# A change to a kernel

A Trainium2 kernel in raw Bass. Each change is traced through the code before it is run; then its result is given, and at the end why.

## The inputs

From the reference program:

~~~python
D_MODEL = 1024
BATCH = 1
SEQ = 256
DEPTH = 2
DEC_BATCH = 8
DEC_SEQ = 8
PAST_LEN = 2048
PAGE_SIZE = 128
BRANCH_W = D_MODEL // 2
H_A = 4
DH_A = BRANCH_W // H_A
H_B = 4
DH_B = BRANCH_W // H_B
H_C = 4
DH_C = BRANCH_W // H_C
W_D = BRANCH_W
CONV_W = 3
N_BRANCH = 4
D_FF = 4 * D_MODEL
CHUNK = 64
ROPE_BASE = 10000.0
LN_EPS = 1e-5
NEG_BIG = -1e30
GATE_CLAMP = 1.0 - 1e-6
ALPHA = (2 * DEPTH) ** 0.25
BETA = (8 * DEPTH) ** -0.25
SPLIT_SIZES = (BRANCH_W,) * 4 + (H_A, H_A) + (BRANCH_W,) * 4 + (BRANCH_W,) * 4 + (BRANCH_W,) * 3
P_IN = 15 * BRANCH_W + 2 * H_A
kernel_name = 'hybrid_mlstm_ret_hgrn2_conv_step'
_drawn_inputs = setup_inputs
def setup_inputs(seed: int = 0) -> dict:
    key = jax.random.key(seed)
    ks = jax.random.split(key, 32)
    f32 = jnp.float32
    nrm = lambda k, s: jax.random.normal(k, s, f32)
    return {
        'x_prompt': nrm(ks[0], (BATCH, SEQ, D_MODEL)),
        'x_sample': nrm(ks[1], (DEC_BATCH, DEC_SEQ, D_MODEL)),
        'state_mlstm_C': 0.5 * nrm(ks[2], (DEPTH, DEC_BATCH, H_A, DH_A, DH_A)),
        'state_mlstm_n': 0.5 * nrm(ks[3], (DEPTH, DEC_BATCH, H_A, DH_A)),
        'state_mlstm_m': 2.0 + nrm(ks[4], (DEPTH, DEC_BATCH, H_A)),
        'state_ret': nrm(ks[5], (DEPTH, DEC_BATCH, H_B, DH_B, DH_B)),
        'state_hgrn': 0.5 * nrm(ks[6], (DEPTH, DEC_BATCH, H_C, DH_C, DH_C)),
        'state_conv': nrm(ks[7], (DEPTH, DEC_BATCH, CONV_W - 1, W_D)),
        'w_in': nrm(ks[8], (DEPTH, D_MODEL, P_IN)) * D_MODEL ** -0.5,
        'b_mlstm_gate': jnp.concatenate([0.1 * nrm(ks[9], (DEPTH, H_A)),
                                         jnp.linspace(3.0, 6.0, H_A, dtype=f32)[None, :] + 0.1 * nrm(ks[10], (DEPTH, H_A))], axis=-1),
        'norm_a': 1.0 + 0.05 * nrm(ks[11], (DEPTH, BRANCH_W)),
        'norm_b': 1.0 + 0.05 * nrm(ks[12], (DEPTH, BRANCH_W)),
        'norm_c': 1.0 + 0.05 * nrm(ks[13], (DEPTH, BRANCH_W)),
        'lb_c': 0.5 * nrm(ks[14], (DEPTH, H_C * DH_C)),
        'conv_w': nrm(ks[15], (DEPTH, CONV_W, W_D)) * CONV_W ** -0.5,
        'w_branch': nrm(ks[16], (DEPTH, N_BRANCH, BRANCH_W, D_MODEL)) * (BRANCH_W ** -0.5 * BETA),
        'w_gate': nrm(ks[17], (DEPTH, D_MODEL, N_BRANCH * D_MODEL)) * D_MODEL ** -0.5,
        'b_gate': 0.1 * nrm(ks[18], (DEPTH, N_BRANCH * D_MODEL)),
        'w_out': nrm(ks[19], (DEPTH, D_MODEL, D_MODEL)) * (D_MODEL ** -0.5 * BETA),
        'ln1_g': 1.0 + 0.05 * nrm(ks[20], (DEPTH, D_MODEL)),
        'ln1_b': 0.02 * nrm(ks[21], (DEPTH, D_MODEL)),
        'ln2_g': 1.0 + 0.05 * nrm(ks[22], (DEPTH, D_MODEL)),
        'ln2_b': 0.02 * nrm(ks[23], (DEPTH, D_MODEL)),
        'w_up': nrm(ks[24], (DEPTH, D_MODEL, D_FF)) * D_MODEL ** -0.5,
        'w_down': nrm(ks[25], (DEPTH, D_FF, D_MODEL)) * (D_FF ** -0.5 * BETA),
    }
def setup_inputs(seed=0):
    import zlib
    import numpy as np
    out = dict(_drawn_inputs(seed))
    spreads = {}
    factors = {'norm_a': 8.0, 'norm_b': 8.0, 'norm_c': 8.0, 'b_gate': 7.052}
    for name, (base, spread) in spreads.items():
        noise = np.random.default_rng([zlib.crc32(name.encode()), seed]).standard_normal(out[name].shape)
        drawn = base * np.exp(spread * noise) if base else spread * noise
        out[name] = __import__('jax').numpy.asarray(drawn.astype(out[name].dtype))
    for name, factor in factors.items():
        out[name] = (out[name] * factor).astype(out[name].dtype)
    return out
~~~

## The kernel

This version passes the check below. Parts that the changes do not touch are left out, as marked.

~~~python
from contextlib import ExitStack
import concourse.bass as bass
from concourse import mybir
ALU = mybir.AluOpType
ACT = mybir.ActivationFunctionType
F32 = mybir.dt.float32
F32R = mybir.dt.float32r
BF16 = mybir.dt.bfloat16
U32 = mybir.dt.uint32
P = 128
DEPTH, SEQ, NB, DS = 2, 256, 8, 8
NS = NB * DS
GROUPS = 4
NQ = NB // GROUPS
T = SEQ + NS
H = 4
DM = 1024
KD = DM // P
# ... lines 19 to 21 left out
EPS = 1e-5
CLAMP = 1.0 - 1e-6
# ... lines 24 to 30 stand in the diff
PN, PCW, PBG, PLN, PLB = 0, 12, 24, 56, 88
NPAR = 92
# ... lines 33 to 43 left out
SPLIT = 32
def slots_of_layer():
    s = []
    for kind in ("vC", "fC", "qC", "gC", "cD", "xD", "bD", "vA", "qA", "kA", "oA", "ifA"):
        s += [("in", kind, h) for h in range(1 if kind == "ifA" else H)]
    def mixed(n):
        for half in range(2):
# ... lines 51 to 55 left out
    for kind in ("vB", "qB", "kB", "gB"):
# ... lines 57 to 64 left out
SLOTS = slots_of_layer()
NSLOT = len(SLOTS)
IN_COL = {"ifA": 2048, "qA": 0, "kA": 512, "vA": 1024, "oA": 1536, "qB": 2056, "kB": 2568, "vB": 3080, "gB": 3592,
          "qC": 4104, "fC": 4616, "vC": 5128, "gC": 5640, "xD": 6152, "bD": 6664, "cD": 7176}
# ... lines 69 to 74 stand in the diff
        if kind == "br":
            t += [("br", a, b), ("br", a, b + 1)]
# ... lines 77 to 81 left out
def turns_values(i):
    return i > 0 and SLOTS[i - 1][0] == "in" and SLOTS[i - 1][1][0] == "v"
def sigmoids(tile):
    return tile[0] == "gate" or tile[0] == "in" and tile[1] in ("fC", "qC", "gC", "oA", "gB")
# ... lines 86 to 91 stand in the diff
    kind, a, _ = tile
    if kind == "vt":
# ... lines 94 to 101 stand in the diff
    full, rest = divmod(n, NTILE)
    per = sum(frees(t) == engine for t in LTILES)
    return full * per + sum(frees(t) == engine for t in LTILES[:rest])
def rounded(engine, n):
    return sum(hi_engine(c) == engine for c in range(n))
BEFORE = "before"
PHASES = {
    "c_log": (("act", BEFORE), ("dve", 0)),
    "c_first": (("act", BEFORE), ("dve", 0)),
    "c_level": (("pe", BEFORE), ("dve", 0), ("act", 1), ("dve", 0), ("dve", 2)),
# ... lines 112 to 118 stand in the diff
    "b_score": (("pe", ("b_rope", 0, 1)), ("dve", 0)),
    "numC": (("pe", ("fin", -1, 2)), ("act", 0), ("pe", ("fin", -1, 1)), ("act", (2, ("fin", -1, 3))), ("dve", ("fin", -1, 0))),
# ... lines 121 to 126 left out
    "finA": (("pe", (("a_sq", 0, 0), ("a_score", 0, 3))), ("dve", 0), ("act", (0, ("fin", -1, 3))), ("dve", 2)),
    "finB": (("pe", (("b_mean", 0, 2), ("num", 0, 4))), ("dve", 0), ("act", (0, ("fin", -1, 3))), ("dve", 2)),
# ... lines 129 to 135 stand in the diff
    return PHASES[stage if stage in PHASES else stage + n]
# ... lines 137 to 148 stand in the diff
        chain += [("b_rope", "B", h, last("gB") + 3), ("b_score", "B", h, 0), ("num", "B", h, 0),
                  ("b_mean", "B", h, 0), ("fin", "B", h, last("gB") + 1)]
    before = {index[("gate", "C", 0)]: "C", index[("br", "A", 0)]: "A", index[("br", "B", 0)]: "B"}
# ... lines 152 to 169 left out
def phase_counts():
    done = {"pe": 0, "act": 0, "dve": 0}
    chain_done = {e: -1 for e in done}
    at, table = {}, []
    for item in SCHEDULE:
# ... lines 175 to 177 left out
        _, stage, n, h = item
# ... lines 179 to 182 left out
        rows = []
        for j, (engine, refs) in enumerate(phases(stage, n)):
            waits = []
            for ref in refs if isinstance(refs, tuple) and not isinstance(refs[0], str) else (refs,):
                if ref == BEFORE:
                    waits += before
                elif isinstance(ref, int):
                    waits.append((rows[ref][0], rows[ref][2]))
# ... lines 191 to 195 left out
            rows.append((engine, waits, done[engine]))
# ... lines 197 to 202 left out
def stages_behind(i):
    found, at = [], None
    for item, rows in zip(SCHEDULE, PHASE_TABLE):
        if item[0] == "slot":
            at = item[1]
        elif at == i:
            found.append((*item[1:], rows))
    return found
# ... lines 211 to 217 stand in the diff
def mixer_end(n):
    return max(rows[-1][2] for item, rows in zip(SCHEDULE, PHASE_TABLE)
               if item[0] == "mix" and item[2] == n and item[1] in ("fin", "d_split"))
def tiles_in(i):
    kind, _, b = SLOTS[i]
# ... lines 223 to 225 left out
TILE_SLOT = slot_of_tile()
def ends_norm(i):
    return {("out", KD - 1, 0): 0, ("down", KD - 1, 3): 1}.get(SLOTS[i])
def norm_input(i):
    kind, a, b = SLOTS[i]
# ... lines 231 to 238 left out
    return (2 * KD - 5) * (q // 2) + (KD - 2) * (q % 2)
# ... lines 240 to 246 stand in the diff
SPREADS = 3
# ... lines 248 to 250 left out
def trunk(nc, w, x, cst, par, ifb, st, n0, m0, cb, y_out, sp_out, ss_out, n_out, m_out, c_out):
    with ExitStack() as ctx:
        def sb(name, shape, dt=F32, where=ctx):
            return where.enter_context(nc.sbuf_tensor(name, shape, dt))
        def sem(name):
# ... lines 256 to 264 stand in the diff
            za = sb("za", [P, 3, H, T], F32, early)
# ... lines 266 to 276 left out
        z12 = mix[:, :, :].rearrange("p (a h) t -> p a h t", a=2)
        gt = zc[:, 2, :, :]
        s0 = sb("s0", [P, 2, NB, P])
        ee = sb("ee", [P, SP4])
# ... lines 281 to 298 left out
        negb = sb("negb", [P, SP4], BF16)
# ... lines 300 to 305 left out
        m0s = sb("m0s", [H, DEPTH, NB])
        capr = sb("capr", [P, SP4], F32R)
# ... lines 308 to 313 stand in the diff
        gb = sb("gb", [P, 3, 2 * H])
# ... lines 315 to 318 left out
        xp = [ctx.enter_context(nc.psum_tensor(f"xp{i}", [P, 512], F32)) for i in range(5)]
        def c_(name, rows=P):
# ... lines 321 to 333 stand in the diff
        act_part = sem("act_part")
        dve_part = sem("dve_part")
# ... lines 336 to 341 stand in the diff
        ln_pair, ln_total, ln_added = sem("ln_pair"), sem("ln_total"), sem("ln_added")
        ln_block, ln_seen = sem("ln_block"), sem("ln_seen")
        up_fixed = sem("up_fixed")
        ln_mean, ln_shift, ln_shifted = sem("ln_mean"), sem("ln_shift"), sem("ln_shifted")
        ln_var, ln_rstd, ln_scaled, y_ready = sem("ln_var"), sem("ln_rstd"), sem("ln_scaled"), sem("y_ready")
# ... lines 347 to 352 stand in the diff
            return (za if n == "A" else zc)[:, 1, h, :]
        def v_of(n, h, tile):
            return (va if n == "A" else vc)[:, h, tile, :]
# ... lines 356 to 397 left out
        def _(sp):
            def early_weights(c, half):
                signal = raw_in[c] if half else raw_half[c]
                sp.dma_start(raw[:, c, HALVES[half], :], w[0, c, :, HALVES[half], :]).then_inc(signal, 16)
            early_weights(0, 0)
            for i in range(KD // 2):
                sp.dma_start(mix[:, 2 * i:2 * i + 2, :], x[:, 2 * i:2 * i + 2, :]).then_inc(x_in[i], 16)
                if i == 0:
# ... lines 406 to 421 stand in the diff
                    if layer == 0 and i == 1 + PARTS:
                        sp.dma_start(ee[:, :], cst[:, NCONST:NCONST + SP4]).then_inc(const_in, 16)
                        for dst, src in ((bif[:, :], ifb), (n0s[:, :, :, :], n0), (m0s[:, :, :], m0),
                                         (cbs[:, :, :, :, :], cb)):
                            sp.dma_start(dst, src).then_inc(small_in, 16)
                    if layer == 0 and i in (6, 7):
                        sp.dma_start(s0[:, i - 6, :, :], st[0, i - 6]).then_inc(s_in[i - 6], 16)
                    for stage, n, h, rows in stages_behind(i - 1):
                        if stage == "fin":
                            sp.wait_ge(mix_done["dve"], layer * PHASES_PER_LAYER["dve"] + rows[1][2])
                            j = state_of(n, h)
                            sp.dma_start(ss_out[layer, j], s0[:, j % 2, :, :]).then_inc(s_out, 16)
                            sp.dma_start(sp_out[layer, j], pst[:, j % 2, :]).then_inc(s_out, 16)
                            if n == "A" and h == H - 1:
                                sp.dma_start(n_out[layer], nou[:, :, :]).then_inc(small_out, 16)
                                sp.dma_start(m_out[layer], mou[:, :]).then_inc(small_out, 16)
                        if stage == "conv" and h == H - 1:
                            sp.wait_ge(mix_done["dve"], layer * PHASES_PER_LAYER["dve"] + rows[-1][2])
                            sp.dma_start(c_out[layer], cou[:, :, :, :]).then_inc(small_out, 16)
                    for stage, n, h, _ in stages_behind(i - 2):
                        j = layer * HEADS_PER_LAYER + state_of(n, h) + 2 if stage == "fin" else DEPTH * HEADS_PER_LAYER
                        if j < DEPTH * HEADS_PER_LAYER:
                            sp.wait_ge(s_out, 32 * (j - 1))
                            sp.dma_start(s0[:, j % 2, :, :],
                                         st[j // HEADS_PER_LAYER, j % HEADS_PER_LAYER]).then_inc(s_in[j % 2], 16)
            for m in range(KD):
                sp.wait_ge(y_ready, m + 1)
                sp.dma_start(y_out[:, m, :], mix[:, m, :]).then_inc(y_sent, 16)
            sp.wait_ge(y_sent, 16 * KD)
            sp.wait_ge(s_out, 32 * DEPTH * HEADS_PER_LAYER)
            sp.wait_ge(small_out, 16 * 3 * DEPTH)
        @block.gpsimd
        def _(pool):
# ... lines 455 to 457 left out
            def shift(q):
                pool.wait_ge(ln_shift, 2 * q + 2)
                pool.wait_ge(ln_seen, KD * (q + 1))
# ... lines 461 to 468 stand in the diff
                    pool.wait_ge(hi_done[hi_engine(c)], rounded(hi_engine(c), c + 1))
# ... lines 470 to 477 stand in the diff
            nc.scalar.preload_act_table_set("natural_log_exp_and_others")
            chain = [0]
            def link(ins):
                chain[0] += 1
                ins.then_inc(act_chain, 1)
                act.wait_ge(act_chain, chain[0])
# ... lines 484 to 493 stand in the diff
                kind, a, b = LTILES[i]
# ... lines 495 to 499 left out
                act.wait_ge(slot_done, layer * NSLOT + TILE_SLOT[i] + 1)
                free = tile_free["act"]
                if kind == "vt":
                    v = va if a == "vA" else vc
                    nc.scalar.activation(v[:, b, :, :], bank[:, 0:3 * P].rearrange("p (a c) -> p a c", a=3),
                                         ACT.Copy).then_inc(free, 1)
# ... lines 506 to 523 left out
                elif a in ("qA", "kA", "qB", "kB"):
                    dst = (q_of if a[0] == "q" else k_of)(a[1], b)
                    nc.scalar.activation(dst, ps, ACT.Copy, scale=KSCALE if a[0] == "k" else 1.0).then_inc(free, 1)
                else:
                    nc.scalar.activation(bd[:, b, :], ps, ACT.Copy).then_inc(free, 1)
            def evict_second(layer, i):
# ... lines 530 to 543 left out
                    nc.scalar.activation(gps[g % BANKS][:, 0:T], t, ACT.Exp, scale=-1.0).then_inc(act_part, 1)
                else:
# ... lines 546 to 552 stand in the diff
                    done(nc.scalar.activation(z12[:, 0, h, :], z12[:, 0, h, :], ACT.Exp))
                elif stage == "c_level":
                    hi = T if LEVELS[h:] and LEVELS[h] == DS // 2 else SEQ
                    z = z12[:, (h + 1) % 2, :, 0:hi]
                    done(nc.scalar.activation(z, z, ACT.Exp))
                elif stage == "c_last":
                    nc.scalar.activation(z12[:, 1, :, :], z12[:, 1, :, :], ACT.Exp)
                    nc.scalar.activation(queries(), sample_tokens(zc[:, 2, :, :]), ACT.Exp)
                    done(nc.scalar.activation(dec[:, :, :], zc[:, 2, :, SEQ + DS - 1:T:DS], ACT.Exp))
                elif stage == "a_gate":
# ... lines 563 to 569 stand in the diff
                elif stage == "a_score":
                    nc.scalar.activation(ee[:, 0:256], xp[0][:, 0:256], ACT.Exp, bias=gb[:, 0, h:h + 1])
# ... lines 572 to 589 left out
            def see_block(layer, which, m):
# ... lines 591 to 604 left out
                nc.scalar.activation(mix[:, m, :], around(m), ACT.Copy).then_inc(ln_seen, 1)
            def statistics(layer, which):
# ... lines 607 to 609 left out
                nc.scalar.activation(sq[:, :], xp[0][:, 0:T], ACT.Copy, scale=-1.0 / KD).then_inc(ln_shift, 1)
# ... lines 611 to 613 left out
            def normalize(layer):
                for m in range(KD):
# ... lines 616 to 618 left out
                                             bias=bias_of(layer, 1, m)).then_inc(y_ready, 1)
                        continue
# ... lines 621 to 627 stand in the diff
                nc.scalar.activation(whi[:, c, HALVES[half], :], raw[:, c, HALVES[half], :], ACT.Copy).then_inc(signal, 1)
            early_hi(0, 0)
            for k in range(KD):
                act.wait_ge(x_in[k // 2], 16)
                nc.scalar.activation(xh[:, k, 0:T], mix[:, k, :], ACT.Copy).then_inc(x_hi, 1)
                if k == 1:
# ... lines 634 to 641 stand in the diff
                for item, rows in zip(SCHEDULE, PHASE_TABLE):
                    if item[0] == "slot":
                        slot_i = item[1]
                        earlier = range(tile - tiles_in(slot_i - 1) if slot_i else 0, tile)
# ... lines 646 to 656 stand in the diff
                        if layer == 0 and slot_i == H - 1:
                            act.wait_ge(setup_lb, 1)
                            nc.scalar.activation(oml[:, 1, :], oml[:, 0, :], ACT.Exp).then_inc(setup_act, 1)
                            act.wait_ge(setup_dve, 1)
                        if layer == 0 and slot_i == 3 * H - 1:
                            act.wait_ge(setup_dve, 2)
# ... lines 663 to 679 left out
        def _(dve):
            V = nc.vector
            chain = [0]
            def link(ins):
                chain[0] += 1
                ins.then_inc(dve_chain, 1)
                dve.wait_ge(dve_chain, chain[0])
            V.memset(whi[:, SPARE, HALVES[0], :].bitcast(F32), 1.0).then_inc(spare_set, 1)
# ... lines 688 to 691 left out
            for k in range(KD):
                dve.wait_ge(x_hi, k + 1)
                V.tensor_tensor(xl[:, k, 0:T], mix[:, k, :], xh[:, k, 0:T].bitcast(F32), ALU.subtract).then_inc(x_lo, 1)
# ... lines 695 to 697 left out
            V.tensor_tensor(oml[:, 0, :], prm[:, 1, PLB:PLB + H], prm[:, 0, PLB:PLB + H], ALU.subtract).then_inc(setup_lb, 1)
# ... lines 699 to 701 left out
            V.memset(oml[:, 0, :], 1.0).then_inc(setup_dve, 1)
            dve.wait_ge(setup_dve, 1)
# ... lines 704 to 712 stand in the diff
                    return
# ... lines 714 to 723 left out
                    V.tensor_tensor(zc[:, 0 if a == "qC" else 3, b, :], gps[g % BANKS][:, 0:T], t,
                                    ALU.mult).then_inc(tile_free["dve"], 1)
            def evict(layer, i):
# ... lines 727 to 736 left out
                if kind == "up":
                    dve.wait_ge(slot_done, layer * NSLOT + TILE_SLOT[i] + 1)
                    link(V.tensor_copy(zg[:, g % BANKS, :], gps[g % BANKS][:, T:TG]))
                    link(V.scalar_tensor_tensor(out=ps, in0=sq[:, :], scalar=zg[:, g % BANKS, 0:1], in1=ps,
                                                op0=ALU.mult, op1=ALU.add))
# ... lines 742 to 748 stand in the diff
                    dve.wait_ge(act_part, act_parts[0])
                if kind == "up":
# ... lines 751 to 753 left out
                    V.tensor_tensor(al[:, a, :], ps, ah[:, a, :].bitcast(F32), ALU.subtract).then_inc(free, 1)
                elif kind == "gate":
                    j = KD * BRANCH[a] + b
                    link(V.tensor_scalar(ps, ps, prm[:, layer, PBG + j:PBG + j + 1], 0.0, ALU.add, ALU.min))
                    V.tensor_tensor(t, ps, t, ALU.subtract).then_inc(free, 1)
                elif kind == "br":
# ... lines 760 to 763 left out
                    if a != "B":
                        V.tensor_tensor(mix[:, b, :], ps, mix[:, b, :], ALU.add).then_inc(free, 1)
# ... lines 766 to 768 left out
                    V.tensor_tensor(al[:, b, :], ps, ah[:, b, :].bitcast(F32), ALU.subtract).then_inc(free, 1)
# ... lines 770 to 798 left out
            def take(level):
# ... lines 800 to 805 left out
                for tile, col in ((0, 0), (1, 256), (2, 384)):
                    rows, w_ = (NS, NS) if tile == 2 else (P, P)
# ... lines 808 to 819 left out
            def spread_values(n, h):
# ... lines 821 to 835 left out
                if n == "A":
                    V.tensor_copy(vw[:, :, P], ee[:, 255:384:128])
                return V.tensor_tensor(vm[:, :, :], v_of(n, h, 2).unsqueeze(1).to_broadcast([P, NQ, P]),
# ... lines 839 to 850 stand in the diff
                elif stage == "c_level" and k == 1:
# ... lines 852 to 874 left out
                elif stage == "a_cum":
                    b = xp[1][:, 0:12].rearrange("p (a c) -> p a c", a=3)
# ... lines 877 to 895 stand in the diff
                    link(V.tensor_scalar(capr[0:H, :], cap[:, :], -1.0, None, ALU.mult))
                    done(V.scalar_tensor_tensor(out=capr[SPLIT:SPLIT + H, :], in0=cap[:, :], scalar=-1.0,
# ... lines 898 to 938 left out
                elif stage == "fin":
# ... lines 940 to 945 left out
                    for g in range(GROUPS):
                        first, new = state_group(g)
                        each = NQ if n == "B" else 1
                        for b in range(0, NQ, each):
                            old = s0[:, j % 2, first + b:first + b + each, :]
                            keep = (1.0 - 2.0 ** (-5 - h)) ** DS if n == "B" else dec[:, h, first + b:first + b + 1]
# ... lines 952 to 1057 left out
            def normalize(layer):
                shifted_at = {}
                def shift(m):
                    chain[0] += 1
                    shifted_at[m] = chain[0]
                    V.scalar_tensor_tensor(out=mix[:, m, :], in0=xp[0][:, 0:T], scalar=-1.0 / KD, in1=mix[:, m, :],
                                           op0=ALU.mult, op1=ALU.add).then_inc(dve_chain, 1)
# ... lines 1065 to 1086 left out
            def low_part(layer, m):
                dve.wait_ge(x_hi, KD * (layer + 1) + m + 1)
                V.scalar_tensor_tensor(out=xl[:, m, 0:T], in0=spread(m), scalar=bias_of(layer, 1, m),
                                       in1=xh[:, m, 0:T].bitcast(F32), op0=ALU.add, op1=ALU.subtract).then_inc(x_lo, 1)
            act_parts = [0]
            dve.wait_ge(setup_pool, 1)
            for layer in range(DEPTH):
                tile = 0
                for item, rows in zip(SCHEDULE, PHASE_TABLE):
                    if item[0] == "slot":
                        slot_i = item[1]
                        earlier = range(tile - tiles_in(slot_i - 1) if slot_i else 0, tile)
# ... lines 1099 to 1105 stand in the diff
                                if n_free:
                                    dve.wait_ge(tile_free["dve"], n_free)
                            if LTILES[tile][0] == "br":
# ... lines 1109 to 1115 left out
                        if layer == 0 and slot_i == 2 * H - 1:
# ... lines 1117 to 1119 left out
                            for r in range(2):
                                rows, lo = slice(NS * r, NS * (r + 1)), NQ * r
# ... lines 1122 to 1133 stand in the diff
                            normalize(layer)
                        continue
# ... lines 1136 to 1143 left out
        def _(pe):
# ... lines 1145 to 1155 left out
            def low_part_ready(c, k):
                if k % HALF == 0:
                    pe.wait_ge(lo_done, 2 * c + 1 + k // HALF)
            def pair(layer, i, tile):
# ... lines 1160 to 1163 left out
                for k0 in range(0, KD, step):
                    if SLOTS[i][0] == "up" and k0 == KD - 2:
                        block_sums(layer)
# ... lines 1167 to 1173 stand in the diff
                                summed = LTILES.index(("br", "B", k))
# ... lines 1175 to 1180 left out
                        if k == KD - 1 and j == 0:
                            last.then_inc(slot_done, 1)
                if turns_values(i):
                    last = turn_values(layer, i, tile)
                last.then_inc(slot_done, 1)
            def turn_values(layer, i, tile):
# ... lines 1187 to 1190 left out
                return turn(bank, vf[:, SLOTS[i - 1][2] % 2, :])
# ... lines 1192 to 1198 stand in the diff
                    pair = Y_PAIR[a]
                    for j in range(2):
                        out = tile_bank(layer, tile + j)[:, 0:T]
                        low_part_ready(c, HALF * j)
# ... lines 1203 to 1209 stand in the diff
                else:
# ... lines 1211 to 1289 left out
            def phase(stage, n, h, k, layer, rows, done):
                if stage in ("c_level", "c_last"):
# ... lines 1292 to 1297 left out
                    for i in range(3 if h <= 1 else 2):
                        lo, w_ = TILES[i]
# ... lines 1300 to 1319 left out
                elif stage == "a_row":
                    for i in range(3):
                        nc.tensor.transpose(xp[2][0:H, i * P:(i + 1) * P], gb[:, i, 0:H], ident)
# ... lines 1323 to 1328 stand in the diff
                    done(M(xp[2][:, 0:384], sel[:, h, :], topr[:, :], start=True, stop=True, skip_group_check=True))
# ... lines 1330 to 1349 left out
                elif stage == "fin":
# ... lines 1351 to 1357 left out
                    for g in range(GROUPS):
                        rows = slice(32 * g, 32 * (g + 1))
# ... lines 1360 to 1367 left out
            for layer in range(DEPTH):
                tile = 0
                for item, rows in zip(SCHEDULE, PHASE_TABLE):
                    if item[0] == "slot":
                        slot_i = i = item[1]
# ... lines 1373 to 1394 left out
def constants():
# ... lines 1396 to 1400 left out
    def put(name, value, rows=P):
# ... lines 1402 to 1426 left out
    half = P // 2
# ... lines 1428 to 1432 left out
    scan = np.ones((P, T))
# ... lines 1434 to 1442 left out
def kernel(x_prompt, x_sample, state_mlstm_C, state_mlstm_n, state_mlstm_m, state_ret, state_hgrn, state_conv,
# ... lines 1444 to 1452 left out
    for layer in range(DEPTH):
        for i, (kind, p, q) in enumerate(SLOTS):
            if p == "ifA":
                src = np.zeros((DM, P), np.float32)
                src[:, 0:2 * H] = w_in[layer][:, IN_COL[p]:IN_COL[p] + 2 * H]
            elif kind == "in":
                src = w_in[layer][:, IN_COL[p] + q * P:IN_COL[p] + (q + 1) * P]
            elif kind == "gate":
                col = DM * BRANCH[p] + q * P
                src = w_gate[layer][:, col:col + P]
            elif kind == "br":
                src = w_branch[layer, BRANCH[p]][:, q * P:(q + 2) * P]
                w[layer, i] = src.reshape(H, P, 2, P).transpose(1, 2, 0, 3).reshape(P, KD, P)
                continue
            elif kind == "out":
                src = w_out[layer][:, p * P:(p + 1) * P]
            elif kind == "up":
                src = w_up[layer][:, p * P:(p + 1) * P]
            else:
                src = w_down[layer][q * DM:(q + 1) * DM, p * P:(p + 1) * P]
# ... lines 1473 to 1496 left out
    y, sp, ss, n, m, c = (np.asarray(r["out_" + name]) for name in outs)
    y = y.transpose(2, 1, 0).reshape(T, DM)
    ss = ss.transpose(0, 3, 1, 2, 4)
    sp = sp[:, None]
# ... lines 1501 to 1507 left out
~~~

## The check

Each version is built for the chip and then run in the instruction-level simulator with its race detector on. The run must end, and the outputs must be finite and agree with the reference within bounds. A version can fail by a data race, a semaphore race, a deadlock, NaN or inf, wrong values, a read of memory that it has not written, or a refusal by the build. The simulator fills memory that was never written with NaN and refuses most reads of bytes that still belong to an earlier tile. The race detector takes semaphore waits and drains, with what follows from them, as order. Queue order serves between TensorE's matmuls and transposes, except in the row-tile case below; on another engine it does not order a compute instruction's write after an earlier compute instruction's read, whatever the distance. It also counts as data races, when nothing orders them, two engines on one PSUM bank and 32-partition quadrant, reads included; two matmuls from different row tiles of one tiling mode into one bank and quadrant; and two Pool instructions in which different Q7 cores both read or both write the same 16 partitions, the cores being counted from each operand's start partition. A wait on an engine's compute instruction covers its earlier compute instructions. Most reads of SBUF or PSUM bytes last written under another tensor's name are refused, padding included.

## Change 1, to the kernel above

~~~diff
--- before.py
+++ after.py
@@ -24,7 +24,8 @@
 NEG = -1e30
 SP4 = 448
 TILES = ((0, P), (P, P), (SEQ, NS))
-RING = 3
+HIGHS = 4
+RAWS = 5
 PARTS = 4
 BANKS = 3
 LEVELS = (4, 8, 16, 32, 64)
@@ -69,6 +70,7 @@
 BRANCH = {"A": 0, "B": 1, "C": 2, "D": 3}
 Y_PAIR = {"C": 0, "A": 1, "B": 0, "D": 1}
 MIXERS = "CAB"
+LATE_SETUP = [SLOTS.index(("in", "vA", h)) for h in range(H)]
 def tiles_of_layer():
     t = []
     for i, (kind, a, b) in enumerate(SLOTS):
@@ -86,6 +88,9 @@
 def gates_before(n):
     full, rest = divmod(n, NTILE)
     return 4 * KD * full + sum(t[0] == "gate" for t in LTILES[:rest])
+def branches_before(n):
+    full, rest = divmod(n, NSLOT)
+    return 2 * KD * full + sum(s[0] == "br" for s in SLOTS[:rest])
 def crossed(i):
     return i > 0 and SLOTS[i][0] == SLOTS[i - 1][0] == "gate"
 def frees(tile):
@@ -94,8 +99,8 @@
         return "act"
     return "dve" if kind != "in" or a in ("fC", "qC", "gC", "gB", "xD") else "act"
 def hi_engine(c):
-    behind = SLOTS[(c - RING) % NSLOT]
-    return "dve" if c >= RING and sigmoids(behind) and behind[1] not in ("qC", "gC") else "act"
+    behind = SLOTS[(c - HIGHS) % NSLOT]
+    return "dve" if c >= HIGHS and sigmoids(behind) and behind[1] not in ("qC", "gC") else "act"
 LTILES = tiles_of_layer()
 NTILE = len(LTILES)
 def freed(engine, n):
@@ -112,7 +117,8 @@
     "c_last": (("pe", BEFORE), ("dve", 0), ("act", 1), ("dve", 0), ("dve", 2)),
     "a_gate": (("pe", BEFORE), ("dve", 0), ("act", 1), ("dve", 2)),
     "a_cum": (("pe", BEFORE), ("dve", 0)),
-    "a_row": (("pe", BEFORE), ("dve", 0)),
+    "a_row": (("pe", BEFORE), ("dve", 0), ("act", 0)),
+    "a_lift": (("dve", BEFORE),),
     "a_exp": (("act", BEFORE), ("dve", 0)),
     "a_score": (("pe", ("fin", -1, 1)), ("dve", 0), ("act", 0), ("dve", 2)),
     "b_rope": (("pe", ("fin", -1, 1)), ("dve", 0)),
@@ -129,7 +135,7 @@
     "conv": (("dve", BEFORE),),
     "d_split": (("dve", BEFORE),),
 }
-COST = {"c_log": 1, "c_first": 1, "c_level": 2, "c_last": 4, "a_gate": 1, "a_cum": 1, "a_row": 2, "a_exp": 1,
+COST = {"c_log": 1, "c_first": 1, "c_level": 2, "c_last": 4, "a_gate": 1, "a_cum": 1, "a_row": 1, "a_lift": 1, "a_exp": 1,
         "a_score": 2, "b_rope": 2, "b_score": 1, "numC": 1, "numA": 2, "a_sq": 1, "numB": 1, "b_mean": 1,
         "finC": 2, "finA": 1, "finB": 1}
 def phases(stage, n):
@@ -137,12 +143,12 @@
 def schedule_of_layer():
     index = {s: i for i, s in enumerate(SLOTS)}
     last = lambda kind: index[("in", kind, H - 1)]
-    chain = [("c_log", "C", h, last("fC") + 1) for h in range(2)]
+    chain = [("c_log", "C", h, last("fC")) for h in range(H)]
     chain += [("c_first", "C", h, last("qC") + 1) for h in range(H)]
     chain += [("c_level", "C", i, last("gC") + 2) for i in range(len(LEVELS) + 1)] + [("c_last", "C", 0, last("gC") + 1)]
     for h in range(H):
         chain += [("num", "C", h, 0), ("fin", "C", h, 0)]
-    chain += [("a_gate", "A", 0, index[("in", "ifA", 0)] + 1), ("a_cum", "A", 0, 0), ("a_row", "A", 0, 0), ("a_exp", "A", 0, 0)]
+    chain += [("a_gate", "A", 0, index[("in", "ifA", 0)] + 1), ("a_cum", "A", 0, 0), ("a_row", "A", 0, 0), ("a_lift", "A", 0, 0), ("a_exp", "A", 0, 0)]
     for h in range(H):
         chain += [("a_score", "A", h, 0), ("num", "A", h, 0), ("a_sq", "A", h, 0), ("fin", "A", h, 0)]
     for h in range(H):
@@ -211,7 +217,7 @@
 def last_tile_of(stage, n, h):
     if n == "D":
         return LTILES.index(("in", "bD", h) if stage == "conv" else ("br", "A", KD - 1))
-    name = {"c_log": ("in", "fC", 2 * h + 1), "c_first": ("in", "qC", h), "a_gate": ("in", "ifA", 0),
+    name = {"c_log": ("in", "fC", h), "c_first": ("in", "qC", h), "a_gate": ("in", "ifA", 0),
             "a_score": ("in", "kA", h), "b_rope": ("in", "kB", h), "num": ("vt", "v" + n, h),
             "fin": ("in", {"C": "gC", "A": "oA", "B": "gB"}[n], h)}.get(stage)
     return None if name is None else LTILES.index(name)
@@ -240,7 +246,7 @@
 HALF = KD // 2
 HALVES = (slice(0, HALF), slice(HALF, KD))
 EARLY = 2
-SPARE = RING - 1
+SPARE = HIGHS - 1
 WARM = 10
 TG = T + 2
 SHIFT_DVE = 5
@@ -256,9 +262,10 @@
             return ctx.enter_context(nc.semaphore(name))
         xh = sb("xh", [P, KD, TG], F32R)
         xl = sb("xl", [P, KD, TG], F32R)
-        raw = sb("raw", [P, RING, KD, P])
-        whi = sb("whi", [P, RING, KD, P], F32R)
-        wlo = sb("wlo", [P, RING, KD, P], F32R)
+        with ExitStack() as arriving:
+            raw = sb("raw", [P, RAWS, KD, P], F32, arriving)
+        low = sb("low", [P, RAWS, KD, P], F32R)
+        whi = sb("whi", [P, HIGHS, KD, P], F32R)
         with ExitStack() as early:
             zc = sb("zc", [P, 4, H, T], F32, early)
             vc = sb("vc", [P, H, 3, P], F32, early)
@@ -308,6 +315,7 @@
         topr = sb("topr", [P, 384], F32R)
         sel = sb("sel", [P, H, P], F32R)
         mou = sb("mou", [H, 1 + NB])
+        fence = sb("fence", [H, NS])
         cbs = sb("cbs", [P, DEPTH, H, NB, 2])
         cou = sb("cou", [P, H, 1 + NB, 2])
         iff = sb("iff", [P, 3, 2 * H])
@@ -321,13 +329,13 @@
             off, n = CONST_AT[name]
             return con[0:rows, off:off + n]
         ident = c_("ident")
-        cap = ee[0:H, :]
+        cap = xp[4][0:H, 0:SP4]
         top = kt[0:H, :, :].rearrange("p a c -> p (a c)")
         first_in, const_in, small_in = sem("first_in"), sem("const_in"), sem("small_in")
         x_in = [sem(f"x_in{i}") for i in range(KD // 2)]
         raw_half = [sem(f"raw_half{i}") for i in range(EARLY)]
         hi_half, spare_set, spare_used = sem("hi_half"), sem("spare_set"), sem("spare_used")
-        raw_in = [sem(f"raw_in{i}") for i in range(RING)]
+        raw_in = [sem(f"raw_in{i}") for i in range(RAWS)]
         lo_done, slot_done = sem("lo_done"), sem("slot_done")
         hi_done = {"act": sem("hi_done_act"), "dve": sem("hi_done_dve")}
         tile_free = {"act": sem("tile_free_act"), "dve": sem("tile_free_dve")}
@@ -336,6 +344,7 @@
         mix_done = {e: sem(f"mix_done_{e}") for e in ("pe", "act", "dve")}
         setup_dve, setup_act, setup_lb, setup_pool = sem("setup_dve"), sem("setup_act"), sem("setup_lb"), sem("setup_pool")
         x_hi, x_lo = sem("x_hi"), sem("x_lo")
+        branch_first = sem("branch_first")
         dve_chain, act_chain = sem("dve_chain"), sem("act_chain")
         gate_ready = sem("gate_ready")
         ln_half, ln_sqsum = sem("ln_half"), sem("ln_sqsum")
@@ -347,6 +356,8 @@
         s_out, small_out, y_sent = sem("s_out"), sem("small_out"), sem("y_sent")
         s_in = [sem("s_in0"), sem("s_in1")]
         block = ctx.enter_context(nc.Block())
+        def low_of(c):
+            return low[:, c % RAWS, :, :]
         def q_of(n, h):
             return (za if n == "A" else zc)[:, 0, h, :]
         def k_of(n, h):
@@ -406,16 +417,16 @@
                     early_weights(0, 1)
             early_weights(1, 0)
             early_weights(1, 1)
-            for c in range(EARLY, RING):
+            for c in range(EARLY, RAWS):
                 sp.dma_start(raw[:, c, :, :], w[0, c]).then_inc(raw_in[c], 16)
             sp.dma_start(ident, cst[:, 0:P]).then_inc(first_in, 16)
             sp.dma_start(prm[:, :, :], par).then_inc(first_in, 16)
             for layer in range(DEPTH):
                 for i in range(NSLOT):
-                    c = layer * NSLOT + i + RING
+                    c = layer * NSLOT + i + RAWS
                     if c < DEPTH * NSLOT:
-                        sp.wait_ge(lo_done, 2 * (c - RING + 1))
-                        sp.dma_start(raw[:, c % RING, :, :], w[c // NSLOT, c % NSLOT]).then_inc(raw_in[c % RING], 16)
+                        sp.wait_ge(slot_done, c - RAWS + 1)
+                        sp.dma_start(raw[:, c % RAWS, :, :], w[c // NSLOT, c % NSLOT]).then_inc(raw_in[c % RAWS], 16)
                     if layer == 0 and 1 <= i < 1 + PARTS:
                         part = slice(P + (i - 1) * (NCON - P) // PARTS, P + i * (NCON - P) // PARTS)
                         sp.dma_start(con[:, part], cst[:, part]).then_inc(const_in, 16)
@@ -461,8 +472,8 @@
                 for m in range(SHIFT_DVE, KD):
                     nc.gpsimd.tensor_tensor(mix[:, m, :], mix[:, m, :], sq[:, :], ALU.add).then_inc(ln_shifted, 1)
             for c in range(DEPTH * NSLOT):
-                if c >= RING and ends_norm((c - RING) % NSLOT) == 1:
-                    shift(2 * ((c - RING) // NSLOT) + 1)
+                if c >= HIGHS and ends_norm((c - HIGHS) % NSLOT) == 1:
+                    shift(2 * ((c - HIGHS) // NSLOT) + 1)
                 if c < EARLY:
                     pool.wait_ge(hi_half, c + 1)
                 else:
@@ -470,8 +481,8 @@
                 for half in HALVES:
                     if c < EARLY and half is HALVES[1]:
                         pool.wait_ge(hi_done["act"], c + 1)
-                    nc.gpsimd.tensor_tensor(wlo[:, c % RING, half, :], raw[:, c % RING, half, :],
-                                            whi[:, c % RING, half, :].bitcast(F32), ALU.subtract).then_inc(lo_done, 1)
+                    nc.gpsimd.tensor_tensor(low_of(c)[:, half, :], raw[:, c % RAWS, half, :],
+                                            whi[:, c % HIGHS, half, :].bitcast(F32), ALU.subtract).then_inc(lo_done, 1)
             shift(2 * DEPTH - 1)
         @block.scalar
         def _(act):
@@ -484,10 +495,10 @@
             def split_hi(c):
                 if c >= DEPTH * NSLOT or hi_engine(c) != "act":
                     return
-                act.wait_ge(raw_in[c % RING], 16 * (c // RING + 1))
-                if c >= RING:
-                    act.wait_ge(slot_done, c - RING + 1)
-                nc.scalar.activation(whi[:, c % RING, :, :], raw[:, c % RING, :, :],
+                act.wait_ge(raw_in[c % RAWS], 16 * (c // RAWS + 1))
+                if c >= HIGHS:
+                    act.wait_ge(slot_done, c - HIGHS + 1)
+                nc.scalar.activation(whi[:, c % HIGHS, :, :], raw[:, c % RAWS, :, :],
                                      ACT.Copy).then_inc(hi_done["act"], 1)
             def evict(layer, i):
                 g = layer * NTILE + i
@@ -546,7 +557,7 @@
                     nc.scalar.activation(t, t, ACT.Exp).then_inc(act_part, 1)
             def phase(stage, n, h, k, layer, done):
                 if stage == "c_log":
-                    z = z12[:, 0, 2 * h:2 * h + 2, :]
+                    z = z12[:, 0, h, :]
                     done(nc.scalar.activation(z, z, ACT.Ln, scale=-1.0, bias=1.0))
                 elif stage == "c_first":
                     nc.scalar.activation(z12[:, 1, h, :], z12[:, 0, h, :], ACT.Exp, scale=-1.0)
@@ -563,7 +574,13 @@
                     link(nc.scalar.activation(af[:, :, :], iff[:, :, H:2 * H], ACT.Abs))
                     link(nc.scalar.activation(af[:, :, :], af[:, :, :], ACT.Exp, scale=-1.0))
                     done(nc.scalar.activation(af[:, :, :], af[:, :, :], ACT.Ln, bias=1.0))
+                elif stage == "a_row":
+                    done(nc.scalar.activation(top[:, 0:T], xp[3][0:H, 0:T], ACT.Copy))
                 elif stage == "a_exp":
+                    if layer:
+                        act.wait_ge(small_out, 16 * 3 * layer)
+                    nc.scalar.activation(mou[:, 0:1], top[:, SEQ - 1:SEQ], ACT.Copy)
+                    link(nc.scalar.activation(mou[:, 1:1 + NB], top[:, SEQ + DS - 1:T:DS], ACT.Copy))
                     nc.scalar.activation(top[:, 0:T], top[:, 0:T], ACT.Exp, scale=-1.0)
                     link(nc.scalar.activation(top[:, T:384], top[:, T:384], ACT.Exp))
                     done(nc.scalar.activation(topr[0:H, :], top[:, :], ACT.Copy))
@@ -621,7 +638,7 @@
                     nc.scalar.activation(xh[:, m, 0:T], spread(m), ACT.Identity,
                                          bias=bias_of(layer, 1, m)).then_inc(x_hi, 1)
                     if m == WEIGHTS_BEHIND:
-                        split_hi(layer * NSLOT + NSLOT - 1 + RING)
+                        split_hi(layer * NSLOT + NSLOT - 1 + HIGHS)
             def early_hi(c, half):
                 act.wait_ge(raw_in[c] if half else raw_half[c], 16)
                 signal = hi_done["act"] if half else hi_half
@@ -634,8 +651,10 @@
                     early_hi(0, 1)
             early_hi(1, 0)
             early_hi(1, 1)
+            for c in range(EARLY, SPARE):
+                split_hi(c)
             act.wait_ge(spare_used, 1)
-            split_hi(2)
+            split_hi(SPARE)
             seconds = [0]
             for layer in range(DEPTH):
                 tile = 0
@@ -646,11 +665,11 @@
                         if not crossed(slot_i):
                             for i in earlier:
                                 evict_second(layer, i)
-                        if ends_norm(slot_i) != 1:
-                            split_hi(layer * NSLOT + slot_i + RING)
                         for _ in range(tiles_in(item[1])):
                             evict(layer, tile)
                             tile += 1
+                        if ends_norm(slot_i) != 1:
+                            split_hi(layer * NSLOT + slot_i + HIGHS)
                         if crossed(slot_i):
                             for i in earlier:
                                 evict_second(layer, i)
@@ -704,9 +723,9 @@
             def split_hi(c):
                 if c >= DEPTH * NSLOT or hi_engine(c) != "dve":
                     return
-                dve.wait_ge(raw_in[c % RING], 16 * (c // RING + 1))
-                dve.wait_ge(slot_done, c - RING + 1) if c >= RING else None
-                V.tensor_copy(whi[:, c % RING, :, :], raw[:, c % RING, :, :]).then_inc(hi_done["dve"], 1)
+                dve.wait_ge(raw_in[c % RAWS], 16 * (c // RAWS + 1))
+                dve.wait_ge(slot_done, c - HIGHS + 1) if c >= HIGHS else None
+                V.tensor_copy(whi[:, c % HIGHS, :, :], raw[:, c % RAWS, :, :]).then_inc(hi_done["dve"], 1)
             def evict_second(layer, i):
                 kind, a, b = LTILES[i]
                 if not sigmoids(LTILES[i]) or kind == "gate" or a == "oA":
@@ -742,7 +761,9 @@
                     if a == 0:
                         dve.wait_ge(ln_rstd, 2 * layer + 1)
                     V.tensor_tensor(ps, ps, rs[:, :], ALU.mult).then_inc(up_fixed, 1)
-                if kind == "br" or a == "xD":
+                if kind == "br" and b % 2 == 0:
+                    dve.wait_ge(branch_first, branches_before(layer * NSLOT + TILE_SLOT[i]) + 1)
+                elif kind == "br" or a == "xD":
                     dve.wait_ge(slot_done, layer * NSLOT + TILE_SLOT[i] + 1)
                 else:
                     act_parts[0] += 1
@@ -839,12 +860,13 @@
                                        mask.unsqueeze(2).to_broadcast([P, NQ, P]), ALU.mult)
             def phase(stage, n, h, k, layer, done):
                 if stage == "c_log":
-                    for hd in (2 * h, 2 * h + 1):
-                        last = V.tensor_tensor_scan(zc[:, 2, hd, :], c_("scan"), z12[:, 0, hd, :], 0.0, ALU.mult, ALU.add)
-                    link(last)
-                    b = zc[:, 2, 2 * h:2 * h + 2, :].rearrange("p h (b m) -> p h b m", m=4)
-                    z = z12[:, 0, 2 * h:2 * h + 2, :].rearrange("p h (b m) -> p h b m", m=4)
-                    done(V.tensor_tensor(z, b, b[:, :, :, 0:1].to_broadcast([P, 2, T // 4, 4]), ALU.subtract))
+                    keep = xp[0][:, 0:T]
+                    if h == 0:
+                        link(V.tensor_copy(keep, c_("scan")))
+                    link(V.tensor_tensor_scan(zc[:, 2, h, :], keep, z12[:, 0, h, :], 0.0, ALU.mult, ALU.add))
+                    b = zc[:, 2, h, :].rearrange("p (b m) -> p b m", m=4)
+                    z = z12[:, 0, h, :].rearrange("p (b m) -> p b m", m=4)
+                    done(V.tensor_tensor(z, b, b[:, :, 0:1].to_broadcast([P, T // 4, 4]), ALU.subtract))
                 elif stage == "c_first":
                     V.tensor_tensor(z12[:, 0, h, :], z12[:, 0, h, :], zc[:, 0, h, :], ALU.mult)
                     done(V.tensor_tensor(z12[:, 1, h, :], z12[:, 1, h, :], zc[:, 1, h, :], ALU.mult))
@@ -877,19 +899,14 @@
                     V.tensor_tensor(gb[:, :, 0:H], iff[:, :, 0:H], b, ALU.subtract)
                     done(V.tensor_copy(gb[:, :, H:2 * H], b))
                 elif stage == "a_row":
-                    link(V.tensor_copy(top[:, 0:T], xp[2][0:H, 0:T]))
-                    V.tensor_tensor_scan(cap[:, 0:SEQ], top[:, 0:SEQ], top[:, 0:SEQ], 0.0, ALU.max, ALU.max)
-                    for b in range(NB):
-                        src = top[:, SEQ + b * DS:SEQ + (b + 1) * DS]
-                        last = V.tensor_tensor_scan(cap[:, 384 + b * DS:384 + (b + 1) * DS], src, src, m0s[:, layer, b:b + 1],
-                                                    ALU.max, ALU.max)
-                    link(last)
-                    if layer:
-                        dve.wait_ge(small_out, 16 * 3 * layer)
-                    V.tensor_tensor(top[:, 0:SEQ], cap[:, 0:SEQ], xp[3][0:H, 0:SEQ], ALU.add)
-                    link(V.tensor_tensor(top[:, SEQ:T], cap[:, 384:SP4], xp[3][0:H, SEQ:T], ALU.add))
-                    V.tensor_copy(mou[:, 0:1], top[:, SEQ - 1:SEQ])
-                    V.tensor_copy(mou[:, 1:1 + NB], top[:, SEQ + DS - 1:T:DS])
+                    firsts = xp[2][0:H, SEQ:T:DS]
+                    link(V.tensor_tensor(firsts, firsts, m0s[:, layer, :], ALU.max))
+                    x = xp[2][0:H, 0:T]
+                    V.tensor_tensor_scan(cap[:, 0:SEQ], c_("scan", H)[:, 0:SEQ], x[:, 0:SEQ], 0.0, ALU.mult, ALU.max)
+                    done(V.tensor_tensor_scan(cap[:, 384:SP4], fence[:, :], x[:, SEQ:T], 0.0, ALU.min, ALU.max))
+                elif stage == "a_lift":
+                    V.tensor_tensor(top[:, 0:SEQ], cap[:, 0:SEQ], top[:, 0:SEQ], ALU.add)
+                    V.tensor_tensor(top[:, SEQ:T], cap[:, 384:SP4], top[:, SEQ:T], ALU.add)
                     V.tensor_tensor(per_seq(top[:, T:384]), m0s[:, layer, :].unsqueeze(2).to_broadcast([H, NB, DS]),
                                     per_seq(cap[:, 384:SP4]), ALU.subtract)
                     link(V.tensor_copy(cap[:, 256:384], cap[:, P:256]))
@@ -1099,7 +1116,7 @@
                         if not crossed(slot_i):
                             for i in earlier:
                                 evict_second(layer, i)
-                        split_hi(layer * NSLOT + slot_i + RING)
+                        split_hi(layer * NSLOT + slot_i + HIGHS)
                         for _ in range(tiles_in(item[1])):
                             if frees(LTILES[tile]) == "dve" and LTILES[tile][0] != "gate":
                                 n_free = freed("dve", layer * NTILE + tile)
@@ -1122,12 +1139,16 @@
                                 V.tensor_tensor(same[rows, :], c_("seqmask", NS)[:, lo:lo + NQ],
                                                 c_("seqmask", NS)[:, 4 + lo:4 + lo + NQ], ALU.add)
                                 V.tensor_tensor(fade[rows, :, :], each[:, :, lo:lo + NQ], each[:, :, 4 + lo:4 + lo + NQ], ALU.add)
-                            for r in range(P // SPLIT):
-                                rows = slice(SPLIT * r, SPLIT * (r + 1))
-                                V.tensor_copy(sel[rows, :, :], ident[rows, SPLIT * r:SPLIT * r + H]
-                                              .unsqueeze(2).to_broadcast([SPLIT, H, P]))
-                            V.tensor_copy(negb[:, :], ee[:, :]).then_inc(setup_dve, 1)
+                            V.tensor_scalar(fence[:, :], c_("scan", H)[:, SEQ:T], -0.5, 3.4e38, ALU.add, ALU.mult).then_inc(setup_dve, 1)
                             dve.wait_ge(setup_dve, 2)
+                        if layer == 0 and slot_i in LATE_SETUP:
+                            r = LATE_SETUP.index(slot_i)
+                            rows = slice(SPLIT * r, SPLIT * (r + 1))
+                            last = V.tensor_copy(sel[rows, :, :], ident[rows, SPLIT * r:SPLIT * r + H]
+                                                 .unsqueeze(2).to_broadcast([SPLIT, H, P]))
+                            if r == P // SPLIT - 1:
+                                last = V.tensor_copy(negb[:, :], ee[:, :])
+                            last.then_inc(setup_dve, 1)
                         if ends_norm(item[1]) is not None:
                             statistics(layer, ends_norm(item[1]))
                         if ends_norm(item[1]) == 1:
@@ -1167,7 +1188,7 @@
                     for j in range(2):
                         if k0 == 0:
                             out[j] = tile_bank(layer, tile - 1 + j)[:, 0:width]
-                        hi, lo = whi[:, (c - 1 + j) % RING], wlo[:, (c - 1 + j) % RING]
+                        hi, lo = whi[:, (c - 1 + j) % HIGHS], low_of(c - 1 + j)
                         low_part_ready(c - 1 + j, k0)
                         for k in range(k0, k0 + step):
                             if SLOTS[i][0] == "out":
@@ -1192,7 +1213,7 @@
             def slot(layer, i, tile):
                 c = layer * NSLOT + i
                 kind, a, b = SLOTS[i]
-                hi, lo = whi[:, c % RING], wlo[:, c % RING]
+                hi, lo = whi[:, c % HIGHS], low_of(c)
                 if kind == "br":
                     if b == 0:
                         pe.wait_ge(mix_done["dve"], layer * PHASES_PER_LAYER["dve"] + mixer_end(a))
@@ -1203,7 +1224,7 @@
                         for k in range(H):
                             last = dense(out, hi[:, 4 * j + k, :], lo[:, 4 * j + k, :], yh[:, pair, k, :],
                                          yl[:, pair, k, :], k == 0, k == H - 1)
-                    last.then_inc(slot_done, 1)
+                        last.then_inc(slot_done if j else branch_first, 1)
                     return
                 if kind == "down":
                     out = tile_bank(layer, tile)[:, 0:T] if b == 0 else gps[(layer * NTILE + tile) % BANKS][:, 0:T]
@@ -1323,6 +1344,8 @@
                         last = nc.tensor.transpose(xp[3][0:H, i * P:(i + 1) * P], gb[:, i, H:2 * H], ident)
                     done(last)
                 elif stage == "a_score":
+                    if layer == 0 and h == 0:
+                        pe.wait_ge(setup_dve, 2 + len(LATE_SETUP))
                     M(xp[0][:, 0:SP4], sel[:, h, :], capr[:, :], start=True, stop=False, skip_group_check=True)
                     M(xp[0][:, 0:SP4], idb[:, :], negb[:, :], start=False, stop=True, skip_group_check=True)
                     scores(xp[1], n, h)
~~~

### Trace

**Step 1. Hunks in order.**
- `RING` (3) becomes `HIGHS` = 4 (`whi`) and `RAWS` = 5 (`raw`, `low`). `LATE_SETUP` names the four vA slots.
- `branches_before`; `hi_engine` now looks 4 slots back.
- `a_row` gains an ACT row. New DVE stage `a_lift`. COST stays 2 in all.
- `c_log` runs one head at a time, from slot `last("fC")`; its tile is `fC, h`.
- `low` takes `raw`'s bytes; `wlo` goes. `fence` is new. `cap` moves from `ee` to `xp[4]`.
- SP waits on `slot_done` instead of `lo_done`. Pool writes `low_of(c)`.
- ACT: `split_hi` comes after `evict`; `a_row` copies `xp[3]` to `top`; `mou` moves to `a_exp`.
- DVE: `branch_first` wait, `keep` in `xp[0]`, new scans, `fence`, late `sel`/`negb`.
- PE: `low_of`, `branch_first`, wait for `setup_dve` 6.

**Step 2. Space and the alias.** The old three rings take 3·3·4096 = 36864 bytes per partition. The new ones take 5·4096 + 4·4096 = 36864. `fence` adds 256 bytes, so growth is small. `raw` is released by `with ExitStack() as arriving`, and `low`, equally large, is allocated next. Each slot is written by DMA as `raw`, read as `raw`, rewritten in place as `low`, then read by PE as `low`. No read meets the wrong name.

**Step 3. Can Pool overwrite `raw` before the high copy has read it?** For c ≥ 2 Pool first waits `hi_done[hi_engine(c)]` at `rounded(..., c + 1)`. For c = 0 and 1 the first half waits `hi_half` and the second waits `hi_done["act"]`. The Pool operation is elementwise over identical addresses. Closed by those waits.

**Step 4. Can the next DMA land too soon?** SP at i = 0 loads c = 5 into slot 0 after `slot_done` ≥ 1. PE reaches that increment only after `low_part_ready(0, ...)` has waited `lo_done` 1 and 2, so Pool and the high copy are behind it. At i = 10, c = 15 waits for `slot_done` 11, which covers slot 10. The last load, c = 2·NSLOT−1, waits 2·NSLOT−5. `raw_in[c % 5]` is awaited at 16·(c//5+1), and its next DMA starts only after slot c has finished, so no other increment can satisfy it.

**Step 5. `whi` reuse.** `split_hi(c)` waits `slot_done` ≥ c−3, covering the PE and Pool reads of slot c−4. Startup: ACT does 0 and 1 in halves, 2 in full, then 3 after `spare_used`; only `whi[:, 3]` holds the warm-up data. Slot 0 then asks for c = 4. Calls ascend, including the one inside `normalize` for NSLOT−1+4, so the per-engine counts match `rounded`.

**Step 6. Does moving ACT's split after evict stall PE?** At slot s ACT supplies c = s+4, while a PE pair needs at most s+2 when s is its first slot. Both waits at s are for `slot_done` s+1. Its load was issued at SP iteration s−1, after `slot_done` s. Pool's shift precedes c = last+4, and PE does not need that slot to finish the norm. No cycle here.

**Step 7. SP is now later; do its other loads close a cycle?** Constants go at i = 1..4 and `ee` at i = 5, after `slot_done` 6; DVE needs them at slot 7. State j+2 is loaded two slots behind fin j, after that slot's PE work. C heads cost 1+2 and others more, so fin j+2 appears to be well behind. The packing lines are left out.

**Step 8. Is `c_log` too early for its tile?** fC3 is slot 7, but `evict_second` for it runs while slot 8 is handled. If c_log 3 stood behind slot 7, ACT would wait for DVE's second eviction while DVE waited inside c_log 3. The four stages cost 1 each. The C chain costs 12+4+12 = 28 from slot 17 and reaches 45, exactly `ifA`+1, which fits one unit per slot. Then c_log falls at 7, 8, 9, 10, and even two per slot would be safe. The packing loop is unprinted, so this rests on the costs rather than a line.

**Step 9. `keep` in `xp[0]`.** Head 0 writes it and links; heads 1 to 3 reuse it. The scan reads one PSUM tensor and one SBUF tensor, as the Trainium skill's PSUM page requires. PE's next printed mixer use is behind a BEFORE wait in `c_level`. Layer 0's statistics on `xp[0]` precede layer 1's `c_log` through ACT's BEFORE row and `slot_done`.

**Step 10. New `a_row` arithmetic.** The eight first columns get max with `m0s`, linked. The prompt scan is max(scan·state, x) from 0, equal to the old running max if `scan` is 1 after column 0; its zeros are set in unprinted lines. `fence` is (0−0.5)·3.4e38 = −1.7e38 at a sequence start and +1.7e38 elsewhere. Thus max(min(fence, state), x) drops the old state at a start and keeps it after. Both scans read one SBUF and one PSUM operand. In `a_lift`, `cap` is always the only PSUM tensor input.

**Step 11. Order around `a_lift`.** PE writes `xp[2]` and `xp[3]` before its done. ACT touches `xp[3]`; DVE touches `xp[2]` and `xp[4]`. These are separate banks. `a_lift` needs both the ACT row and the DVE row. `chain_done` is kept per engine and `before` is a list, which points at both; the lines forming it are left out. A last-row-only list would leave the read of `cap` unordered.

**Step 12. `mou` and the removed wait.** DVE's `small_out` wait is gone; ACT has it in `a_exp` before writing `mou`. DVE's `a_exp` row waits for ACT, so later `nou` writes stay covered. The second `mou` copy is linked before `top` is overwritten. SP's wait on fin A reaches ACT through DVE.

**Step 13. Late setup.** `setup_dve` is 1, then 2 at slot 7 with `fence`, then 3 to 6 at the vA slots. PE waits for 6 before the first `sel`/`negb` read. DVE passes vA3 well before `a_score`. ACT's write to `ee` follows PE's `a_score` row. Whether an unprinted C stage writes `ee` before vA3 cannot be seen.

**Step 14. `branch_first`.** One increment per br slot, 16 per layer = 2·KD. The first slot waits 1 and layer 1's first waits 17. Even tiles match j = 0; odd ones keep `slot_done`. The two outputs are adjacent tiles.

**Step 15. Weighing.** No certain fault was met. The leftover risks are the race in step 11, the deadlock in step 8 and unseen users of `xp[4]` or `ee`. The riskiest new access is the in-place `low` over `raw`, closed by `pool.wait_ge(hi_done[hi_engine(c)], ...)` and `sp.wait_ge(slot_done, c - RAWS + 1)`. A pass is forecast.

Verdict before the run: it passes the check (chance of passing: 77 in 100).

### Result

The version passed the check. It also gave the right result on a Trainium2 chip.

## Why change 1 passed

A near version produced NaN or inf:

~~~text
NonfiniteError: fence has 256 nonfinite elements, 100%
~~~

From that version to this one:

~~~diff
--- before.py
+++ after.py
@@ -1140,5 +1140,5 @@
                                                 c_("seqmask", NS)[:, 4 + lo:4 + lo + NQ], ALU.add)
                                 V.tensor_tensor(fade[rows, :, :], each[:, :, lo:lo + NQ], each[:, :, 4 + lo:4 + lo + NQ], ALU.add)
-                            V.tensor_scalar(fence[:, :], c_("scan", H)[:, SEQ:T], -0.5, 6e38, ALU.add, ALU.mult).then_inc(setup_dve, 1)
+                            V.tensor_scalar(fence[:, :], c_("scan", H)[:, SEQ:T], -0.5, 3.4e38, ALU.add, ALU.mult).then_inc(setup_dve, 1)
                             dve.wait_ge(setup_dve, 2)
                         if layer == 0 and slot_i in LATE_SETUP:
~~~

The easiest place to break is the new `fence`, which separates the eight sequences inside one scan. It holds (`scan` − 0.5) times an immediate. A sequence start needs a very low value, so that `ALU.min` discards the old state and `ALU.max` then takes `x`. Every other column needs a very high value that leaves the state alone.

The line that keeps this right is `V.tensor_scalar(fence[:, :], c_("scan", H)[:, SEQ:T], -0.5, 3.4e38, ALU.add, ALU.mult)`. The largest finite fp32 number is about 3.403e38, so 3.4e38 is representable and the products are ±1.7e38, both finite.

The near version differs only in `6e38`. Its intended products, ±3e38, would also fit. The immediate itself does not: the Trainium skill says that an instruction immediate on the Vector engine is fp32, and 6e38 becomes infinity. Infinity times ±0.5 is infinite in every element. `fence` is `[H, NS]`, 4 × 64 = 256, which matches "256 nonfinite elements, 100%".

The deciding rule, an fp32 immediate, comes from the skill; the range is that of the format; the message names the buffer. What infinite fences would do to the scan's result is not run.

The trace in hindsight. The forecast was right. Step 10 decided it: "(0−0.5)·3.4e38 = −1.7e38" and +1.7e38 elsewhere are correct. It evaluated the products but did not ask whether the immediate fits fp32, which is what separates the near version. Recounted: 36864 bytes before and after, `slot_done` 2·NSLOT−5 for the last load, 28 units from slot 17 to 45, `setup_dve` 6, and 16 branch slots.

Step 8 rested on the unprinted packing loop, step 11 on the lines forming `before`, step 13 on unseen writers of `ee`. Step 10's "always the only PSUM tensor input" rested partly on the left-out `in1` of the `capr` line. The pass settles these doubts for the checker; the run on the chip gave the right result.

To carry over. When a change builds a sentinel by scaling with a huge immediate on the Vector engine, check that the immediate itself fits fp32, as well as the product.
